# A change to a kernel

A Trainium2 kernel in raw Bass. Each change is traced through the code before it is run; then its result is given, and at the end why.

## The inputs

From the reference program:

~~~python
D_MODEL = 2048
BATCH = 1
SEQ = 512
DEPTH = 1
HEAD_DIM = 64
DIFF_HEADS = D_MODEL // 4 // (2 * HEAD_DIM)
FOX_HEADS = D_MODEL // 4 // HEAD_DIM
NSA_HEADS = D_MODEL // 2 // HEAD_DIM
NSA_GROUPS = 4
NSA_HPG = NSA_HEADS // NSA_GROUPS
CMP_BLOCK = 32
CMP_STRIDE = 16
CMP_HIDDEN = 256
SEL_BLOCK = 64
SEL_TOPK = 16
WINDOW = 512
QBLK = 128
NUM_BUCKETS = 32
MAX_DISTANCE = 128
N_GROUPS = 8
EXPERTS_PER_GROUP = 8
N_EXPERTS = N_GROUPS * EXPERTS_PER_GROUP
TOP_K_EXPERTS = 2
D_EXPERT = D_MODEL // 8
MOE_CHUNK = 128
RMS_EPS = 1e-6
NEG_INF = -1e30
SEL_FORCE = 1e4
D_IN = sum(SPLIT_SIZES)
D_MIX = DIFF_HEADS * 2 * HEAD_DIM + FOX_HEADS * HEAD_DIM + NSA_HEADS * HEAD_DIM
kernel_name = "hybrid_diff_fox_nsa_hmoe"
_drawn_inputs = setup_inputs
def setup_inputs(seed: int = 0) -> dict:
    key = jax.random.key(seed)
    ks = jax.random.split(key, 24)
    def nrm(k, shape, scale):
        return jax.random.normal(k, shape, jnp.float32) * scale
    return {
        "x": nrm(ks[0], (BATCH, SEQ, D_MODEL), 1.0),
        "ln1": 1.0 + nrm(ks[1], (DEPTH, D_MODEL), 0.02),
        "w_in": nrm(ks[2], (DEPTH, D_MODEL, D_IN), D_MODEL ** -0.5),
        "diff_lambda": nrm(ks[3], (DEPTH, 4, HEAD_DIM), 0.1),
        "diff_subln": 1.0 + nrm(ks[4], (DEPTH, 2 * HEAD_DIM), 0.02),
        "fox_bf": 1.0 + 3.0 * jax.random.uniform(ks[5], (DEPTH, FOX_HEADS), jnp.float32),
        "cmp_pos_k": nrm(ks[6], (DEPTH, CMP_BLOCK, HEAD_DIM), 0.1),
        "cmp_w1_k": nrm(ks[7], (DEPTH, CMP_BLOCK * HEAD_DIM, CMP_HIDDEN), (CMP_BLOCK * HEAD_DIM) ** -0.5),
        "cmp_w2_k": nrm(ks[8], (DEPTH, CMP_HIDDEN, HEAD_DIM), CMP_HIDDEN ** -0.5),
        "cmp_pos_v": nrm(ks[9], (DEPTH, CMP_BLOCK, HEAD_DIM), 0.1),
        "cmp_w1_v": nrm(ks[10], (DEPTH, CMP_BLOCK * HEAD_DIM, CMP_HIDDEN), (CMP_BLOCK * HEAD_DIM) ** -0.5),
        "cmp_w2_v": nrm(ks[11], (DEPTH, CMP_HIDDEN, HEAD_DIM), CMP_HIDDEN ** -0.5),
        "t5_table": nrm(ks[12], (NUM_BUCKETS, DIFF_HEADS + NSA_HEADS), 0.5),
        "w_out": nrm(ks[13], (DEPTH, D_MIX, D_MODEL), D_MIX ** -0.5),
        "ln2": 1.0 + nrm(ks[14], (DEPTH, D_MODEL), 0.02),
        "router_group_w": nrm(ks[15], (DEPTH, D_MODEL, N_GROUPS), D_MODEL ** -0.5),
        "router_group_b": nrm(ks[16], (DEPTH, N_GROUPS), 0.01),
        "router_expert_w": nrm(ks[17], (DEPTH, D_MODEL, N_EXPERTS), D_MODEL ** -0.5),
        "router_expert_b": nrm(ks[18], (DEPTH, N_EXPERTS), 0.01),
        "w_gate": nrm(ks[19], (DEPTH, N_EXPERTS, D_MODEL, D_EXPERT), D_MODEL ** -0.5),
        "w_up": nrm(ks[20], (DEPTH, N_EXPERTS, D_MODEL, D_EXPERT), D_MODEL ** -0.5),
        "w_down": nrm(ks[21], (DEPTH, N_EXPERTS, D_EXPERT, D_MODEL), D_EXPERT ** -0.5),
        "ln_f": 1.0 + nrm(ks[22], (D_MODEL,), 0.02),
    }
def setup_inputs(seed=0):
    import zlib
    import numpy as np
    out = dict(_drawn_inputs(seed))
    spreads = {}
    factors = {'diff_lambda': 8.0,
     'diff_subln': 13.616,
     'cmp_pos_k': 42.181,
     'router_group_b': 16.552,
     'router_expert_b': 27.818,
     'ln_f': 7.974,
     'cmp_w1_k': 2.998,
     'cmp_w2_k': 2.75,
     'cmp_pos_v': 4.65,
     'ln2': 5.193}
    for name, (base, spread) in spreads.items():
        noise = np.random.default_rng([zlib.crc32(name.encode()), seed]).standard_normal(out[name].shape)
        drawn = base * np.exp(spread * noise) if base else spread * noise
        out[name] = __import__('jax').numpy.asarray(drawn.astype(out[name].dtype))
    for name, factor in factors.items():
        out[name] = (out[name] * factor).astype(out[name].dtype)
    return out
~~~

## The kernel

This version passes the check below. Parts that the changes do not touch are left out, as marked.

~~~python
import math
from contextlib import ExitStack
import numpy as np
import concourse.bass as bass
from concourse import mybir
F32 = mybir.dt.float32
F32R = mybir.dt.float32r
BF16 = mybir.dt.bfloat16
I32 = mybir.dt.int32
U32 = mybir.dt.uint32
ALU = mybir.AluOpType
ACT = mybir.ActivationFunctionType
# ... lines 13 to 17 left out
KT = D // P
# ... lines 19 to 58 left out
C_ALL = C_ROWS + P
# ... lines 60 to 65 left out
STEPS = {"diff": DIFF_STEPS, "fox": FOX_STEPS, "nsa": NSA_STEPS}
UNITS = 4
assert DIFF_HEADS == UNITS and FOX_HEADS == 2 * UNITS and GROUPS == UNITS
HEADS = [(kind, u) for kind in ("diff", "fox", "nsa") for u in range(UNITS)]
ALL = [(g, kind, HEADS[g][1], pr, qb) for g in range(len(HEADS)) for kind, pr, qb in STEPS[HEADS[g][0]]]
START = [[step[0] for step in ALL].index(g) for g in range(len(HEADS))] + [len(ALL)]
FOX0, NSA0 = START[UNITS], START[2 * UNITS]
LOOK = 3
# ... lines 74 to 76 left out
def column_tiles():
    out = [(None, "misc", ((BF, FOX_HEADS), (CG, 3 * NSA_HEADS)))]
    out += [(None, "cmp", ((CKC + j * P, P),)) for j in range(4)]
    for g, (kind, u) in enumerate(HEADS):
        for name in UNIT_TILES[kind]:
            if kind == "nsa" and name in ("v", "k"):
                a, b = (CVS, CVW) if name == "v" else (CKS, CKW)
                pieces = ((a + u * HD, HD), (b + u * HD, HD))
            elif kind == "nsa":
                pieces = ((CQ + (2 * u + (name == "q1")) * P, P),)
            else:
                pieces = (({"diff": {"q": AQ, "k": AK, "v": AV}, "fox": {"q": BQ, "k": BK, "v": BV}}[kind][name] + u * P, P),)
            out.append((g, name, pieces))
    return out
COLUMNS = column_tiles()
ALL_TILES = len(COLUMNS)
FIRST = [[c[0] for c in COLUMNS].index(g) for g in range(len(HEADS))] + [ALL_TILES]
OUT_LIST = [(m, 1) for m in range(NT)] + [(m, c) for m in range(NT) for c in (2, 3, 0)]
OUT_PIECES = len(OUT_LIST)
LOADS = [len(c[2]) for c in COLUMNS] + OUT_PIECES * [1]
ALL_WEIGHTS = ALL_TILES + OUT_PIECES
LANDED = [16 * sum(LOADS[i] for i in range(n % RING, n + 1, RING)) for n in range(ALL_WEIGHTS)]
def stagings(n, on_act):
    g, name, _ = COLUMNS[n]
    if name == "cmp":
        return 0
    if name == "k":
        return int(HEADS[g][0] == "nsa") if on_act else 1
    if not on_act:
        return 0
    return 2 if name in ("v", "misc") else 1
STAGED_A = [sum(stagings(i, True) for i in range(n)) for n in range(ALL_TILES + 1)]
STAGED_V = [sum(stagings(i, False) for i in range(n)) for n in range(ALL_TILES + 1)]
TURNED = [sum(COLUMNS[i][1] in ("misc", "v") for i in range(n)) for n in range(ALL_TILES + 1)]
def fillings():
    out = [([], []) for _ in range(len(ALL))]
    for g in range(len(HEADS) - 1):
        lo, hi = max(START[g] - LOOK, 0), START[g + 1] - LOOK
        slots = [(n, half) for n in range(lo, hi) for half in range(2 if len(STEPS[HEADS[g][0]]) == NT else 1)]
        if len(slots) < 4:
            (n, half), last = slots[0], slots[-1]
            for i in range(FIRST[g + 1], FIRST[g + 2]):
                out[n][half].append((i, 0, KT, False))
                n, half = last
                if COLUMNS[i][1] == "v":
                    out[n][half].append((i, KT, KT, True))
            continue
        slots = slots[:-1]
        tiles = range(FIRST[g + 1], FIRST[g + 2])
        turns = sum(COLUMNS[i][1] == "v" for i in tiles)
        places, at = len(slots) - turns, 0
        for j, i in enumerate(tiles):
            parts = (j + 1) * places // len(tiles) - j * places // len(tiles)
            assert parts > 0
            for a in range(parts):
                n, half = slots[at]
                out[n][half].append((i, a * KT // parts, (a + 1) * KT // parts, False))
                at += 1
            if COLUMNS[i][1] == "v":
                n, half = slots[at]
                out[n][half].append((i, KT, KT, True))
                at += 1
        assert at == len(slots)
    return out
FILL = fillings()
def filling(n, half):
    return FILL[n][half]
OUT_FIRST = START[-2]
def out_group(n):
    return divmod(n - OUT_FIRST, NT) if 0 <= n - OUT_FIRST < NT * NT else None
def split_parts():
    places = [(n, half) for n in range(len(ALL)) for half in range(2)]
    begins, ends = {}, {}
    for z, (n, half) in enumerate(places):
        for tile, lo, hi, _ in FILL[n][half]:
            if lo == 0:
                begins[tile] = z
            if lo < hi == KT:
                ends[tile] = z
    out = {place: [] for place in places}
    for i in range(SPLIT_V, ALL_TILES):
        window = [z for z in range(ends[i - 2] + 1, begins[i]) if places[z][0] < NSA0 or places[z][1] == 1]
        window = window[:-1] if len(window) > 3 else window
        for part in range(4):
            out[places[window[part * len(window) // 4]]].append((i, part))
    return out
SPLIT_V = FIRST[9] + 1
SPLITS = split_parts()
CAP = 64
PASSES = T // CAP
PER = PER_GROUP
SLOTS = 6
CHUNKS = 3 * E_ALL
ONCE = (SLOTS,)
FAST_SLOTS = SLOTS + 1
HALF = PER // 2 * CAP
BANK_ORDER = (0, 2, 1, 3)
TURN4 = (0, 1, 2, 3) * 3 + (0, 2, 3, 0)
TURN3 = (0, 1, 2) * 5 + (0,)
def last_user(turn, j):
    return max((i for i in range(j) if turn[i] == turn[j]), default=None)
assert 2 * CAP == P and CHUNKS % SLOTS == 0 and PER % 2 == 0
def slot_of(n):
    return None if n in ONCE else n if n < SLOTS else (n - len(ONCE)) % FAST_SLOTS
def loads_before(n):
    return sum(slot_of(i) == slot_of(n) for i in range(n))
SLOT_LOADS = [sum(slot_of(i) == s for i in range(CHUNKS - 3)) for s in range(FAST_SLOTS)]
OUT_OF_RANGE = 4096
def constants():
    c = np.zeros((P, C_ALL), np.float32)
    p = np.arange(P)
    c[:, C_IDENT:C_IDENT + P] = np.eye(P, dtype=np.float32)
    c[:, C_TRI:C_TRI + TRI_W] = p[:, None] <= np.arange(TRI_W)[None, :] - 3 * P
    rel = 2 * P - 1 - np.arange(STRIP)
    half = BUCKETS // 2
    n = np.maximum(rel, 0)
    nf = np.maximum(n, half).astype(np.float32)
    large = half + (np.log(nf / np.float32(half)) / np.float32(math.log(MAX_DISTANCE / half))
                    * np.float32(BUCKETS - half)).astype(np.int32)
    bucket = np.where(n < half, n, np.minimum(large, BUCKETS - 1))
    strip = np.zeros((BUCKETS + 1, STRIP), np.float32)
    seen = rel >= 0
    strip[bucket[seen], np.arange(STRIP)[seen]] += 1.0
    strip[BUCKETS - 1, seen] -= 1.0
    strip[BUCKETS, ~seen] = 1.0
    c[:BUCKETS + 1, C_BUCKET:C_BUCKET + STRIP] = strip
    t = np.arange(T).reshape(NT, P)
    end = CMP_STRIDE * np.arange(CMP_PAD) + CMP_BLOCK - 1
    valid = (end[None, None, :] <= t[:, :, None]) & (np.arange(CMP_PAD) < N_CMP)
    c[:, C_CMASK:C_CANY] = np.where(valid, 0.0, NEG).transpose(1, 0, 2).reshape(P, -1)
    c[:, C_CANY:C_DIAG] = valid.any(-1).T
# ... lines 208 to 212 left out
class Chain:
# ... lines 214 to 221 left out
    def __call__(self, ins):
        ins.then_inc(self.sem, 1)
        self.local += 1
        if self.reg is None:
# ... lines 226 to 238 left out
ALL_STEPS = len(ALL)
VALUES = [sum(step[1] != "cmp" for step in ALL[:n]) for n in range(ALL_STEPS + 1)]
V_COPIES = [sum(step[1] not in ("cmp", "diff") for step in ALL[:n]) for n in range(ALL_STEPS + 1)]
OUTS = [sum(step[1] in ("diff", "fox", "win", "both") for step in ALL[:n]) for n in range(ALL_STEPS + 1)]
def hybrid_block_moe_kernel(nc, x_in, ln1, w_in, diff_lambda, diff_subln, fox_bf, cmp_pos_k, cmp_w1_k,
# ... lines 244 to 246 left out
    with ExitStack() as ctx:
# ... lines 248 to 256 left out
        KB = 256
# ... lines 258 to 303 left out
        hi = region(MIX0 + 16 * KB, KT, P, memory=rounded)
        lo = region(MIX0 + 24 * KB, KT, P, memory=rounded)
# ... lines 306 to 508 left out
        def _(sp):
# ... lines 510 to 524 left out
            def load(n):
# ... lines 526 to 528 left out
                for col, width in COLUMNS[n][2]:
# ... lines 530 to 586 left out
            for n in range(ALL_TILES, ALL_WEIGHTS):
# ... lines 588 to 594 left out
                if n == ALL_TILES + NT + RING + 1:
                    sp.wait_ge(out_done, OUTS[ALL_STEPS])
# ... lines 597 to 660 left out
        def _(pool):
# ... lines 662 to 723 left out
        def _(pe):
# ... lines 725 to 738 left out
            def project_half(tokens, lo, hi):
                for k in range(lo, hi):
# ... lines 741 to 755 left out
            def project(n, out, lo, hi, width=P):
                if lo == 0 and n < SPLIT_V:
                    pe.wait_ge(w_split, n + 1)
                elif lo == 0:
                    pe.wait_ge(w_split_v, n - SPLIT_V + 1)
                high, low = w_high[n % 2], w_low[n % RING]
                for k in range(lo, hi):
                    for i, (w, h) in enumerate(((high, hT_high), (low, hT_high), (high, hT_low))):
                        ins = mm(out, w[:, k, 0:width], h[:, k, :], start=k == 0 and i == 0, stop=k == KT - 1 and i == 2)
                if hi == KT:
                    ins.then_inc(projected, 1)
            def project_unit(n, lo, hi):
                if lo == 0:
# ... lines 769 to 771 left out
                project(n, PJ[:], lo, hi)
# ... lines 773 to 826 left out
            def scores(n):
                g, kind, u, pr, qb = ALL[n]
                par, q, keys = n % 2, q_live[g % 2], k_live[g % 2]
                if n == START[g]:
                    pe.wait_ge(staged_a, STAGED_A[FIRST[g + 1]])
                    pe.wait_ge(staged_v, STAGED_V[FIRST[g + 1]])
                if n >= 2:
                    pe.wait_ge(exp_done, n - 1)
                for half in range(2):
                    rows = slice(half * HD, (half + 1) * HD)
                    cols = slice(qb * P, (qb + 1) * P)
                    if kind == "cmp":
                        for p2 in range(2):
                            ins = mm(S[:, par, half, p2 * CMP_PAD:(p2 + 1) * CMP_PAD], q[p2][rows, cols],
                                     kcT[rows, u, :], start=True, stop=True)
                    elif kind != "both":
                        W = (qb + 1) * P
                        ins = mm(S[:, par, half, 0:W], q[pr][rows, cols], keys[kind == "win"][rows, 0:W],
                                 start=True, stop=True)
                if kind == "both":
                    W = (qb + 1) * P
                    for win in range(2):
                        for half in range(2):
                            rows = slice(half * HD, (half + 1) * HD)
                            ins = mm(S[:, par, half, win * W:(win + 1) * W], q[pr][rows, cols], keys[win][rows, 0:W],
                                     start=True, stop=True)
                ins.then_inc(scores_ready, 1)
            def transpose_probs(n):
                g, kind, u, pr, qb = ALL[n]
# ... lines 856 to 858 left out
                else:
                    for half in range(1 if kind == "diff" else 2):
                        for kb in range((qb + 1) * (2 if kind == "both" else 1)):
                            ins = nc.tensor.transpose(PT[:, half, kb * P:(kb + 1) * P],
                                                      probs[:, n % 2, half, kb * P:(kb + 1) * P], ident)
                ins.then_inc(transposed, 1)
            def values(n):
                g, kind, u, pr, qb = ALL[n]
                par, v = n % 2, v_live[g % 3]
                pe.wait_ge(pT_copied_a, n + 1)
                pe.wait_ge(pT_copied_v, V_COPIES[n + 1])
                if kind == "cmp":
                    return
                if n == 0:
                    pe.wait_ge(cmp_ready, 1)
                if n >= 2:
                    pe.wait_ge(out_done, OUTS[n - 1])
                if kind == "diff":
                    for kb in range(qb + 1):
                        ins = mm(O[:, par, 0, :], pT[:, 0, kb * P:(kb + 1) * P], v[:, kb, :],
                                 start=kb == 0, stop=kb == qb)
                else:
                    if kind in ("slc", "both"):
                        mm(O[:, pr, 0, :], vblk[:, u, pr * P:(pr + 1) * P], cmp_pT, start=True, stop=False)
                    blocks = [(part, kb) for part in (("slc", "win") if kind == "both" else (kind,)) for kb in range(qb + 1)]
                    for j, (part, kb) in enumerate(blocks):
                        for half in range(2):
                            rows = slice(half * HD, (half + 1) * HD)
                            cols = {"fox": rows, "slc": slice(0, HD), "win": slice(HD, P)}[part]
                            o = O[rows, par if kind == "fox" else pr, 0, :]
                            ins = mm(o, v[:, kb, cols], pT[:, half, j * P:(j + 1) * P],
                                     start=kind == "fox" and kb == 0, stop=part != "slc" and kb == qb)
                ins.then_inc(outs_ready, 1)
            def fill(n, half):
                for tile, lo, hi, turns in filling(n, half):
                    if lo < hi:
                        project_unit(tile, lo, hi)
                    if turns:
                        turn(tile)
            def piece(n):
                return [w[:].rearrange("p k n -> p (k n)").rearrange("p (k n) -> p k n", k=4)
                        for w in (w_high[n % 2], w_low[n % RING])]
            def out_products(out, n, t, first, last):
                c, (w_hi, w_lo) = OUT_LIST[n - ALL_TILES][1], piece(n)
                for i in range(4):
                    for k, (a, b) in enumerate(((mixT_high_r, w_hi), (mixT_high_r, w_lo), (mixT_low_r, w_hi))):
                        ins = mm(out, a[:, 4 * c + i, t * P:(t + 1) * P], b[:, i, :],
                                 start=first and i == 0 and k == 0, stop=last and i == 3 and k == 2)
                return ins
            def fill_out(n):
                if out_group(n) is None:
                    return
                m, t = out_group(n)
                if m == 0 and t == 0:
                    pe.wait_ge(staged_a, STAGED_A[ALL_TILES])
                    pe.wait_ge(staged_v, STAGED_V[ALL_TILES])
                    pe.wait_ge(mix_low, 1)
                else:
                    pe.wait_ge(part_added, NT * m + t)
                if t == 0:
# ... lines 919 to 928 stand in the diff
                transpose_probs(n)
                fill(n, 1)
                if n + LOOK < ALL_STEPS:
                    scores(n + LOOK)
            values(ALL_STEPS - 1)
            diff_banks = (PT[:, 0, :], PT[:, 1, :], PJ[:], Oflat)
            turn_banks = (PT[:, 0, :], PT[:, 1, :], Oflat, S[:, 0, 0, :])
            def turn_tile(t):
                for j in range(4):
                    g = 4 * t + j
                    if g >= 4:
                        pe.wait_ge(x2_copied, g - 3)
                    if j == 0:
                        pe.wait_ge(wo_added, NT * (NT - 1) + t + 1)
                    for i in range(4):
                        ins = nc.tensor.transpose(turn_banks[j][:, i * P:(i + 1) * P], x_sb[:, t, 4 * j + i:D:KT], ident)
                    ins.then_inc(x2_transposed, 1)
            pe.wait_ge(diff_ready, 1)
            for u in range(UNITS):
                if u == UNITS - 1:
                    pe.wait_ge(out_done, OUTS[ALL_STEPS])
                for t in range(NT):
                    ins = nc.tensor.transpose(diff_banks[u][:, t * P:(t + 1) * P], diff_rows[:, t, u * P:(u + 1) * P],
                                              ident)
                ins.then_inc(diff_turned, 1)
            for m in range(NT):
                for j in range(3):
                    n = ALL_TILES + NT + 3 * m + j
                    c = OUT_LIST[n - ALL_TILES][1]
                    pe.wait_ge(w_split, SPLIT_V + n - ALL_TILES + 1)
                    if c > 0:
                        pe.wait_ge(mix_low, c)
                    else:
                        pe.wait_ge(diff_low, UNITS)
                    for t in range(NT):
                        if j == 0 and m >= 1:
                            pe.wait_ge(wo_added, NT * (m - 1) + t + 1)
                        ins = out_products(S[:, t // 2, t % 2, :], n, t, j == 0, j == 2)
                        if j == 2:
                            ins.then_inc(wo_ready, 1)
                    if j < 2:
                        ins.then_inc(projected, 1)
            R = N_GROUPS + E_ALL
            def add_logits(t):
                pe.wait_ge(x2_copied, 4 * t + 4)
                for k in range(KT):
                    ins = mm(PJ[:, t * R:(t + 1) * R], hT[:, k, t * P:(t + 1) * P], rw_sb[:, k, :],
                             start=k == 0, stop=k == KT - 1)
                return ins
            pe.wait_ge(rw_ready, 1)
            turn_tile(0)
            for t in range(1, NT):
                turn_tile(t)
                add_logits(t - 1)
            add_logits(NT - 1).then_inc(logits_ready, 1)
            def place_rows(c):
                pe.wait_ge(row_hot_ready, c + 1)
                fence(c)
                for t in range(NT):
                    ins = mm(acc[:, 2, 0:2 * N_GROUPS], row_hot[:, t, :], placed[:, t, :], start=t == 0, stop=t == NT - 1)
# ... lines 989 to 1030 left out
            def pick_half(g, h):
# ... lines 1032 to 1037 left out
                for j in range(KT):
# ... lines 1039 to 1042 left out
                    if i is not None:
                        pe.wait_ge(xT_v if i % 2 else xT_a, copies_ahead(0, g) + h * 8 + i // 2 + 1)
                    slots = pick[:, h * HALF:(h + 1) * HALF]
                    mm(place[turn[j]][:, 0:HALF], hi[:, j, :], slots, start=True, stop=False)
                    mm(place[turn[j]][:, 0:HALF], lo[:, j, :], slots, start=False, stop=True).then_inc(picked, 1)
            def pick_rows(c, g, first):
# ... lines 1049 to 1055 left out
                for j in range(KT):
# ... lines 1057 to 1060 left out
                    if i is not None:
                        pe.wait_ge(xT_v if i % 2 else xT_a, copies_ahead(c, g) + (i // 2 + 1))
                    fence(c, g)
                    mm(place[TURN4[j]], hi[:, j, :], pick, start=True, stop=False)
                    mm(place[TURN4[j]], lo[:, j, :], pick, start=False, stop=True).then_inc(picked, 1)
            def chunk_landed(c, g, e8, kind):
                slot = (3 * e8 + kind) % SLOTS
                before = (c - 1) * (CHUNKS // SLOTS) + g * (3 * PER // SLOTS) + (SLOT_LOADS[slot] + (3 * e8 + kind) // SLOTS)
                if isinstance(c, int):
# ... lines 1070 to 1073 left out
                    slot, before = slot_of(n), loads_before(n)
                if not ends_all(c, g, e8):
                    pe.wait_ge(ex_in[slot], before * 16 + 16)
# ... lines 1077 to 1182 left out
        def _(act):
# ... lines 1184 to 1194 left out
            def round_after(n):
                if n + 2 < ALL_WEIGHTS:
                    round_tile(n + 2)
# ... lines 1198 to 1220 left out
            def take_out(n):
                g, name, _ = COLUMNS[n]
# ... lines 1223 to 1238 left out
                else:
                    ins = fn(q_live[g % 2][name == "q1"], unit0.get(n, PJ[:]), ACT.Copy, scale=SIGN[kind] * SCALE)
                ins.then_inc(staged_a, 1)
            def take_turned(n):
                g = COLUMNS[n][0]
# ... lines 1244 to 1249 left out
            take_out(0)
            round_after(0)
            act.wait_ge(strip_ready, 1)
            fn(strip_sb[0:T5_HEADS, :], Oflat[0:T5_HEADS, 0:STRIP], ACT.Copy, scale=-1.0).then_inc(strip_copied, 1)
            def copy_kv(j):
                act.wait_ge(projected, 2 + j)
                for e in range(2):
                    ins = fn(kv2[0:HD, 2 * j + e, :], S[e * HD:(e + 1) * HD, j // 2, j % 2, :], ACT.Copy)
                ins.then_inc(kv_copied_a, 1)
                round_after(1 + j)
            copy_kv(0)
            act.wait_ge(turned, 1)
            fn(fg[:].rearrange("p t n -> p (t n)"), PJ[:, 0:NT * MISC], ACT.Copy).then_inc(staged_a, 1)
            act.wait_ge(staged_a, 2)
            fn(gates, fg[:, :, FOX_HEADS:], ACT.Exp, scale=-1.0).then_inc(g_exp, 1)
            copy_kv(1)
            act.wait_ge(f_in, 1)
            fn(fz[:, 1], fz[:, 0], ACT.Abs).then_inc(f_exp, 1)
            act.wait_ge(f_exp, 1)
            fn(fz[:, 1], fz[:, 1], ACT.Exp, scale=-1.0).then_inc(f_exp, 1)
            act.wait_ge(f_exp, 2)
            fn(fz[:, 1], fz[:, 1], ACT.Ln, bias=1.0).then_inc(f_log, 1)
            copy_kv(2)
            copy_kv(3)
            V0, Q0, K0 = range(FIRST[0], FIRST[1])
            take_out(V0)
            round_after(V0)
            take_turned(V0)
            take_out(Q0)
            round_after(Q0)
            act.wait_ge(cum_turned, 1)
            fn(negc_sb[0:FOX_HEADS, :], PT[0:FOX_HEADS, 1, :], ACT.Copy, scale=-1.0).then_inc(cum_copied_a, 1)
            act.wait_ge(gelu_in, 1)
            fn(gl_a, gl_a, ACT.Tanh, scale=math.sqrt(2 / math.pi)).then_inc(gelu_tanh, 1)
            act.wait_ge(projected, K0 + 1)
            round_after(K0)
            def exps(n):
                g, kind, u, pr, qb = ALL[n]
                par = n % 2
                act.wait_ge(max_ready, n + 1)
                if n >= 2:
                    act.wait_ge(transposed, n - 1)
                if kind == "cmp":
                    ins = fn(probs[:, par, 0, 0:P].rearrange("p (h n) -> p h n", h=2), S[:, par, :, 0:2 * CMP_PAD],
                             ACT.Exp, scale=-1.0)
                elif kind == "both":
                    W = (qb + 1) * P
                    for half in range(2):
                        for win in range(2):
                            keys = slice(win * W, (win + 1) * W)
                            ins = fn(probs[:, par, half, keys], S[:, par, half, keys], ACT.Exp,
                                     bias=nmx_both[:, par, half, win:win + 1], scale=SIGN[kind],
                                     accum_out=rsum_both[:, par, half, win:win + 1])
                else:
                    for half in range(2):
                        ins = fn(probs[:, par, half, 0:(qb + 1) * P], S[:, par, half, 0:(qb + 1) * P], ACT.Exp,
                                 bias=nmx[:, par, half:half + 1], scale=SIGN[kind], accum_out=rsum[:, par, half:half + 1])
                ins.then_inc(exp_done, 1)
            def copy_pT(n):
                kind, qb = ALL[n][1], ALL[n][4]
# ... lines 1310 to 1322 stand in the diff
                if kind in ("cmp", "slc"):
                    return
                act.wait_ge(outs_ready, VALUES[n + 1])
                if kind == "diff":
                    ins = fn(diff_rows[:, qb, u * P:(u + 1) * P], O[:, n % 2, 0, :], ACT.Copy)
                elif kind == "fox":
                    ins = fn(mixT[:, UNITS + u, cols], O[:, n % 2, 0, :], ACT.Copy)
                else:
                    ins = fn(mixT[:, 2 * UNITS + 2 * u + pr, cols], O[:, pr, 0, :], ACT.Copy)
                ins.then_inc(out_done, 1)
            def round_mix(c):
                act.wait_ge(out_done, OUTS[START[4 * c] if c < 3 else ALL_STEPS])
                fn(mixT_high_r[:, 4 * c:4 * c + 4, :], mixT[:, 4 * c:4 * c + 4, :], ACT.Copy).then_inc(mix_high, 1)
            exps(0)
            exps(1)
            for n in range(ALL_STEPS):
                after_fill(n, 0)
                if n >= 1:
                    out_copy(n - 1)
# ... lines 1342 to 1347 stand in the diff
                if n == NSA0:
                    root(dss, NT + 1)
                if n == START[-2] - LOOK:
                    act.wait_ge(projected, ALL_TILES)
                    round_mix(1)
                if n == START[-2] + 7:
                    round_mix(2)
            out_copy(ALL_STEPS - 1)
            round_mix(3)
            for u, bank in enumerate((PT[:, 0, :], PT[:, 1, :], PJ[:], Oflat)):
                act.wait_ge(diff_turned, u + 1)
                fn(mixT_high_r[:, u, :], bank, ACT.Copy).then_inc(diff_high, 1)
            for n in range(ALL_TILES + NT, ALL_TILES + NT + 2):
                round_after(n)
            turn_banks = (PT[:, 0, :], PT[:, 1, :], Oflat, S[:, 0, 0, :])
            def turn_copy(g):
                t, j = divmod(g, 4)
                act.wait_ge(x2_transposed, g + 1)
                fn(hT[:, 4 * j:4 * j + 4, t * P:(t + 1) * P], turn_banks[j].rearrange("p (a b) -> p a b", a=4), ACT.Copy)\
                    .then_inc(x2_copied, 1)
            for m in range(NT):
                for t in range(NT):
                    act.wait_ge(wo_added, NT * m + t + 1)
                    n = NT * m + t
                    if n >= 3:
                        act.wait_ge(row2_sum, n - 2)
                    fn(sq[n % 3], x_sb[:, t, m * T:(m + 1) * T], ACT.Square, accum_out=ss2[:, t, m:m + 1])\
                        .then_inc(row2_sum, 1)
                    if m == NT - 1 and t == NT - 2:
                        for g in range(4):
                            turn_copy(g)
                for n in range(ALL_TILES + NT + 3 * m + 2, ALL_TILES + NT + 3 * m + 5):
                    round_after(n)
            for g in range(4, 4 * NT):
                turn_copy(g)
                if g == 4 + NT:
                    for t in range(NT):
                        root(ss[:, t:t + 1], NT + 2 + t)
            act.wait_ge(g_max, 1)
            fn(g_tmp[:, 1], g_tmp[:, 0], ACT.Exp).then_inc(g_exped, 1)
            def split_high(c, g, i, b, q):
                if q == 0:
                    act.wait_ge(xg_in[b], (c * (N_GROUPS // 2) + i) * 16 + 16)
                rows = xg[b].rearrange("r (p k) -> r k p", k=KT)
                fn(hi[:, 4 * q:4 * q + 4, :], rows[:, 4 * q:4 * q + 4, :], ACT.Copy,
                   scale=row_rstd[:, bass.ds(g, 1)]).then_inc(split_a, 1)
            def copy_picked(c, g, first):
                place = first_banks if first else whole_banks
                for j in range(0, KT, 2):
                    act.wait_ge(picked, picks_ahead(c, g) + (j + 1))
                    fn(xT[:, :, j, :], place[TURN4[j]].rearrange("p (h s) -> p h s", h=2), ACT.Copy, scale=ln2_sb[:, j:j + 1])\
                        .then_inc(xT_a, 1)
            def copy_half(g, h):
                place, turn = half_places(g, h)
                for j in range(0, KT, 2):
                    act.wait_ge(picked, picks_ahead(0, g) + h * KT + j + 1)
                    fn(xT[:, 0, j, :], place[turn[j]][:, 0:HALF], ACT.Copy, scale=ln2_sb[:, j:j + 1]).then_inc(xT_a, 1)
            def square_rows(c, g, b):
                done = c * N_GROUPS + g
                for n, q in enumerate(BANK_ORDER):
                    act.wait_ge(acc_added, done * NT + (n + 1))
# ... lines 1409 to 1464 left out
        def _(dve):
# ... lines 1466 to 1527 left out
            def take_out(n):
                g, name, _ = COLUMNS[n]
# ... lines 1530 to 1537 left out
                else:
                    ins = v.tensor_copy(k_live[g % 2][0], unit0.get(n, PJ[:]))
# ... lines 1540 to 1561 left out
            def row_max(n):
                g, kind, u, pr, qb = ALL[n]
# ... lines 1564 to 1608 left out
            def normalise(n):
                g, kind, u, pr, qb = ALL[n]
                par, W = n % 2, (qb + 1) * P
                dve.wait_ge(exp_done, n + 1)
                p1, p2 = probs[:, par, 0, 0:W], probs[:, par, 1, 0:W]
                if kind == "cmp":
                    pr4 = probs[:, par, 0, 0:P].rearrange("p (h u n) -> p h u n", h=2, u=2)
                    link(v.tensor_reduce(csum, pr4, AX_X, ALU.add))
                    g4 = gates[:, qb, u * 4:u * 4 + 4].rearrange("p (u h) -> p h u", h=2)
                    link(v.reciprocal(csum, csum))
                    link(v.scalar_tensor_tensor(ccoef, g4, consts[:, C_CANY + qb:C_CANY + qb + 1], csum,
                                                ALU.mult, ALU.mult))
                    ins = v.tensor_tensor(pr4, pr4, bcast(ccoef, 3, CMP_PAD), ALU.mult)
                elif kind == "diff":
                    link(v.reciprocal(rinv[:, par, :], rsum[:, par, :]))
                    link(v.tensor_scalar(p2, p2, rinv[:, par, 1:2], neglam, ALU.mult, ALU.mult))
                    ins = v.scalar_tensor_tensor(p1, p1, rinv[:, par, 0:1], p2, ALU.mult, ALU.add)
                elif kind == "both":
                    link(v.reciprocal(rinv_both[:, par], rsum_both[:, par]))
                    for half in range(2):
                        for win in range(2):
                            p = probs[:, par, half, win * W:(win + 1) * W]
                            gate = NSA_HEADS * (1 + win) + u * 4 + pr * 2 + half
                            ins = v.tensor_scalar(p, p, rinv_both[:, par, half, win:win + 1], gates[:, qb, gate:gate + 1],
                                                  ALU.mult, ALU.mult)
                else:
                    c = rinv[:, par, :]
                    link(v.reciprocal(c, rsum[:, par, :]))
                    which = NSA_HEADS * (1 if kind == "slc" else 2) + u * 4 + pr * 2
                    for half, p in enumerate((p1, p2)):
                        if kind == "fox":
                            ins = v.tensor_scalar(p, p, c[:, half:half + 1], None, ALU.mult)
                        else:
                            ins = v.tensor_scalar(p, p, c[:, half:half + 1], gates[:, qb, which + half:which + half + 1],
                                                  ALU.mult, ALU.mult)
                ins.then_inc(normed, 1)
            def copy_pT(n):
                kind, qb = ALL[n][1], ALL[n][4]
                if kind not in ("cmp", "diff"):
                    dve.wait_ge(transposed, n + 1)
                    w = (qb + 1) * P * (2 if kind == "both" else 1)
                    v.tensor_copy(pT[:, 1, 0:w], PT[:, 1, 0:w]).then_inc(pT_copied_v, 1)
            def split_quarters(n, half):
                for tile, part in SPLITS[n, half]:
                    if part == 0:
                        dve.wait_ge(w_rounded, tile + 1)
                    ks = slice(4 * part, 4 * part + 4)
                    ins = v.tensor_tensor(w_low[tile % RING][:, ks, :], ring[tile % RING][:, ks, :],
                                          w_high[tile % 2][:, ks, :].bitcast(F32), ALU.subtract)
                    if part == 3:
                        ins.then_inc(w_split_v, 1)
            md = diff_rows.rearrange("p t (h d) -> p t h d", h=DIFF_HEADS)
            def diff_squares(t):
                link(v.tensor_tensor(squares, md[:, t], md[:, t], ALU.mult))
                link(v.tensor_reduce(dss[:, t * 4:(t + 1) * 4], squares, AX_X, ALU.add))
            def diff_scale(t):
                link(v.tensor_tensor(md[:, t], md[:, t], bcast(drs[:, t * 4:(t + 1) * 4], 2, 2 * HD), ALU.mult))
                link(v.tensor_tensor(md[:, t], md[:, t], bcast(subln_sb, 1, DIFF_HEADS), ALU.mult))
            def after_fill(n, half):
                for tile, lo, hi, turns in filling(n, half):
                    if lo < hi == KT:
                        take_out(tile)
            def add_part(n):
                if out_group(n) is None:
                    return
                m, t = out_group(n)
                if m == 0 and t == 0:
                    dve.wait_ge(x_back, 16 * NT)
                dve.wait_ge(part_ready, NT * m + t + 1)
                xs = x_sb[:, t, m * T:(m + 1) * T]
                v.tensor_tensor(xs, xs, PJ[:], ALU.add).then_inc(part_added, 1)
            row_max(0)
# ... lines 1681 to 1693 stand in the diff
                if n == FOX0 + 2:
                    dve.wait_ge(out_done, OUTS[FOX0])
                if n in range(FOX0 + 2, NSA0, 4):
                    diff_squares((n - FOX0) // 4)
                if n == NSA0 - 1:
                    v.tensor_scalar(dss, dss, 1.0 / (2 * HD), EPS, ALU.mult, ALU.add).then_inc(ms_ready, 1)
                if n == NSA0 + 1:
                    dve.wait_ge(root_ready, NT + 1)
                    link(v.reciprocal(drs, dss))
                if n in range(NSA0 + 2, NSA0 + 2 + NT):
                    diff_scale(n - NSA0 - 2)
                if n == NSA0 + 2 + NT:
                    dve.sem_inc(diff_ready, 1)
            for u, bank in enumerate((PT[:, 0, :], PT[:, 1, :], PJ[:], Oflat)):
                dve.wait_ge(diff_high, u + 1)
                if u == 0:
                    dve.wait_ge(diff_turned, UNITS)
                v.tensor_tensor(mixT_low_r[:, u, :], bank, mixT_high_r[:, u, :].bitcast(F32), ALU.subtract)\
                    .then_inc(diff_low, 1)
            def add_out(m, t):
                dve.wait_ge(wo_ready, NT * m + t + 1)
                xs = x_sb[:, t, m * T:(m + 1) * T]
                v.tensor_tensor(xs, xs, S[:, t // 2, t % 2, :], ALU.add).then_inc(wo_added, 1)
            for m in range(NT):
                if m == NT - 2:
                    dve.wait_ge(rw_in, 32)
                    v.tensor_tensor(rw_sb, rw_sb, bcast(ln2_sb, 2, N_GROUPS + E_ALL), ALU.mult).then_inc(rw_ready, 1)
                for t in range(NT):
                    add_out(m, t)
            for t in range(NT):
                dve.wait_ge(row2_sum, NT * (NT - 1) + t + 1)
                link(v.tensor_reduce(ss[:, t:t + 1], ss2[:, t:t + 1, :], AX_X, ALU.add))
                v.tensor_scalar(ss[:, t:t + 1], ss[:, t:t + 1], 1.0 / D, EPS, ALU.mult, ALU.add).then_inc(ms_ready, 1)
            dve.wait_ge(root_ready, 2 * NT + 1)
            link(v.reciprocal(rstd, ss))
            dve.wait_ge(logits_ready, 1)
            R = N_GROUPS + E_ALL
            link(v.tensor_tensor(logits, PJ[:, 0:NT * R].rearrange("p (t r) -> p t r", t=NT), bcast(rstd, 2, R), ALU.mult))
            link(v.tensor_tensor(logits, logits, bcast(rb_sb, 1, NT), ALU.add))
            g_log, e_all = logits[:, :, 0:N_GROUPS], logits[:, :, N_GROUPS:]
            g_m, g_sum, g_c, d12, ex, v1, v2, one_e, p_g, c1 = [r_tmp[:, j] for j in (0, 1, 2, 3, 4, 5, 6, 7, 8, 9)]
            def is_best(vals, best, cands, n):
                link(v.tensor_reduce(best, vals, AX_X, ALU.max))
                link(v.tensor_tensor(cands, vals, bcast(best, 2, n), ALU.is_equal))
            def first_of(onehot, cands, order, tmp, n):
                link(v.tensor_tensor(cands, cands, bcast(order, 1, NT), ALU.mult))
                link(v.tensor_reduce(tmp, cands, AX_X, ALU.max))
                link(v.tensor_tensor(onehot, cands, bcast(tmp, 2, n), ALU.is_equal))
            g_hot = g_tmp[:, 3]
            is_best(g_log, g_m, g_tmp[:, 2], N_GROUPS)
            first_of(g_hot, g_tmp[:, 2], revi[:, 0:N_GROUPS], g_c, N_GROUPS)
            v.tensor_copy(group_hot[:], g_hot).then_inc(group_ready, 1)
            v.tensor_tensor(g_tmp[:, 0], g_log, bcast(g_m, 2, N_GROUPS), ALU.subtract).then_inc(g_max, 1)
            v.tensor_tensor(placed[:, :, 0:N_GROUPS], g_hot, bcast(tok_m[:], 2, N_GROUPS), ALU.mult)
            v.tensor_tensor(placed[:, :, N_GROUPS:], g_hot, bcast(rstd, 2, N_GROUPS), ALU.mult)
            link(v.tensor_scalar(g_tmp[:, 4], g_hot, -2.0 * NEG, NEG, ALU.mult, ALU.add))
            link(v.tensor_tensor(e_log.rearrange("p t (g e) -> p t g e", g=N_GROUPS),
                                 e_all.rearrange("p t (g e) -> p t g e", g=N_GROUPS),
                                 bcast(g_tmp[:, 4], 3, PER_GROUP), ALU.min))
            dve.wait_ge(cums_ready, 1)
# ... lines 1754 to 1770 left out
            def split_low(c, g, i, b, q):
# ... lines 1772 to 1775 left out
                v.scalar_tensor_tensor(lo[:, 4 * q:4 * q + 4, :], rows[:, 4 * q:4 * q + 4, :], row_rstd[:, bass.ds(g, 1)],
                                       hi[:, 4 * q:4 * q + 4, :].bitcast(F32), ALU.mult, ALU.subtract).then_inc(split_v, 1)
# ... lines 1778 to 1923 left out
def kernel(**inputs):
# ... lines 1925 to 1928 left out
    for name in _INS:
        a = np.ascontiguousarray(inputs[name])
        arrays[f"in_{name}"] = a
        args.append(nc.dram_tensor(f"in_{name}", a.shape, mybir.dt.from_np(a.dtype), kind="ExternalInput").ap())
    arrays["table"] = constants()
    args.append(nc.dram_tensor("table", (P, C_ALL), F32, kind="ExternalInput").ap())
# ... lines 1935 to 1938 left out
~~~

## The check

Each version is built for the chip and then run in the instruction-level simulator with its race detector on. The run must end, and the outputs must be finite and agree with the reference within bounds. A version can fail by a data race, a semaphore race, a deadlock, NaN or inf, wrong values, a read of memory that it has not written, or a refusal by the build. The simulator fills memory that was never written with NaN and refuses most reads of bytes that still belong to an earlier tile. The race detector takes semaphore waits and drains, with what follows from them, as order. Queue order serves between TensorE's matmuls and transposes, except in the row-tile case below; on another engine it does not order a compute instruction's write after an earlier compute instruction's read, whatever the distance. It also counts as data races, when nothing orders them, two engines on one PSUM bank and 32-partition quadrant, reads included; two matmuls from different row tiles of one tiling mode into one bank and quadrant; and two Pool instructions in which different Q7 cores both read or both write the same 16 partitions, the cores being counted from each operand's start partition. A wait on an engine's compute instruction covers its earlier compute instructions. Most reads of SBUF or PSUM bytes last written under another tensor's name are refused, padding included.

## Change 1, to the kernel above

~~~diff
--- before.py
+++ after.py
@@ -919,10 +919,13 @@
                     pe.wait_ge(w_split, SPLIT_V + m + 1)
                 ins = out_products(PJ[:], ALL_TILES + m, t, True, True)
                 ins.then_inc(part_ready, 1)
-            for n in range(LOOK):
+            for n in range(LOOK - 1):
                 scores(n)
+            fill(0, 0)
+            scores(LOOK - 1)
             for n in range(ALL_STEPS):
-                fill(n, 0)
+                if n > 0:
+                    fill(n, 0)
                 fill_out(n)
                 if n >= 1:
                     values(n - 1)
@@ -1310,13 +1313,17 @@
                 act.wait_ge(transposed, n + 1)
                 w = P if kind == "cmp" else (qb + 1) * P * (2 if kind == "both" else 1)
                 fn(cmp_pT if kind == "cmp" else pT[:, 0, 0:w], PT[:, 0, 0:w], ACT.Copy).then_inc(pT_copied_a, 1)
+            finished = []
             def after_fill(n, half):
                 for tile, lo, hi, turns in filling(n, half):
                     if lo < hi == KT:
                         take_out(tile)
-                        round_after(tile)
+                        finished.append(tile)
                     if turns:
                         take_turned(tile)
+            def round_finished():
+                while finished:
+                    round_after(finished.pop(0))
             def out_copy(n):
                 g, kind, u, pr, qb = ALL[n]
                 cols = slice(qb * P, (qb + 1) * P)
@@ -1342,6 +1349,7 @@
                 copy_pT(n)
                 if n + 2 < ALL_STEPS:
                     exps(n + 2)
+                round_finished()
                 after_fill(n, 1)
                 if out_group(n) is not None and out_group(n)[1] == NT - 1:
                     round_after(ALL_TILES + out_group(n)[0])
@@ -1681,13 +1689,16 @@
             row_max(1)
             normalise(0)
             for n in range(ALL_STEPS):
-                after_fill(n, 0)
+                ends_k = any(COLUMNS[tile][1] == "k" and lo < hi == KT for tile, lo, hi, _ in filling(n, 0))
+                if n + 2 < ALL_STEPS:
+                    row_max(n + 2)
                 add_part(n)
                 split_quarters(n, 0)
-                if n + 2 < ALL_STEPS:
-                    row_max(n + 2)
+                if ends_k:
+                    normalise(n + 1)
+                    after_fill(n, 0)
                 copy_pT(n)
-                if n + 1 < ALL_STEPS:
+                if not ends_k and n + 1 < ALL_STEPS:
                     normalise(n + 1)
                 after_fill(n, 1)
                 split_quarters(n, 1)
~~~

### Trace

**Step 1. The hunks in order.**
- PE prologue: `scores(0)`, `scores(1)`, `fill(0, 0)`, `scores(2)`. In the loop, `fill(n, 0)` runs only for n > 0. It touches PJ, S, w_high, w_low, w_split, projected and scores_ready.
- ACT `after_fill`: `round_after(tile)` becomes `finished.append(tile)`, and a new `round_finished` drains the list. It touches ring, w_high and w_rounded.
- ACT loop: `round_finished()` is placed after `exps(n + 2)` and before `after_fill(n, 1)`.
- DVE loop: `row_max(n + 2)` moves to the front. `after_fill(n, 0)` runs only when a "k" tile ends in half 0, and then after `normalise(n + 1)`. It touches max_ready, normed, staged_v, k_live and PJ.

**Step 2. The PE hoist.** Do `fill(0, 0)` and its consumers still meet? `exps(0)` and `exps(1)` need only `row_max(0)` and `row_max(1)`, which need `scores(0)` and `scores(1)`, both issued before the fill. ACT then enters `after_fill(0, 0)` and waits for the projection that PE has issued. DVE's `row_max(2)` needs `scores(2)`, which follows the fill. For tile 8 the fill needs w_split, and tile 8 was rounded by `round_after(Q0)` before the loop. The hoist waits on nothing later than itself.

**Step 3. The DVE skip of `after_fill(n, 0)`.** Is a staging lost when `ends_k` is false? `stagings(n, False)` gives 1 only for "k" (and 0 for "cmp", "v", "q" and "misc"), so tiles of other names owe no staged_v increment. The middle of DVE's `take_out` is left out, but this count agrees with skipping it. When "k" ends in half 0, the call still runs in the same iteration n, and `scores(START[g])` that waits for staged_v is at PE iteration START[g] − 3, while the fillings stop at START[g] − 4. `normalise(n + 1)` waits for exp_done of n + 2, that is `exps(n + 1)`, which ACT issued in iteration n − 1 (or in the prologue). No cycle arises from this part.

**Step 4. `row_max(n + 2)` at the front.** It needs scores_ready n + 3, from `scores(n + 2)`, which PE issues at the end of iteration n − 1 (in the prologue for n = 0). PE does not need DVE's iteration n for it. It now stands before both `split_quarters` calls of the iteration, so `exps(n + 2)` can go before DVE waits for w_rounded in `split_quarters(n, 1)`, as the deferred rounding requires. That wait closes for split tiles: a tile that ends at (m, 1) is rounded on ACT in iteration m + 1, after `copy_pT(m + 1)`, whose transposes need `normalise(m + 1)` of DVE iteration m, already issued.

**Step 5. The rounding schedule by number.** `COLUMNS` starts with misc (0) and four cmp tiles (1 to 4). `V0, Q0, K0 = range(FIRST[0], FIRST[1])` says three tiles for a diff unit, so V0 = 5, Q0 = 6, K0 = 7, unit 1 holds 8, 9, 10, and unit 2 starts at 11. `round_after(n)` calls `round_tile(n + 2)`. The prologue covers: after 0, tile 2; after 1 to 4, tiles 3 to 6; after 5, 6 and 7, tiles 7, 8 and 9. Inside the loop, finishing tile 8 must round 10, finishing 9 must round 11, and finishing 10 must round 12.

**Step 6. The first fillings.** `DIFF_STEPS` is left out. The diff steps are one per `qb`, since `diff_rows[:, qb, ...]` is written once per step and qb runs over NT = 4 blocks, so START[1] = 4 and START[2] = 8. For g = 0: lo = 0, hi = 4 − 3 = 1, slots (0,0) and (0,1), fewer than 4. The short branch gives FILL[0][0] = [(8, 0, 16)] and FILL[0][1] = [turn of 8, (9, 0, 16), (10, 0, 16)]. For g = 1: n from 1 to 4, eight slots, seven kept, one turn, six places, two parts per tile. So (11, 0, 8) stands at (1,0), (11, 8, 16) at (1,1), the turn at (2,0), tile 12 at (2,1) and (3,0), tile 13 at (3,1) and (4,0).

**Step 7. Iteration 0 on ACT.** `after_fill(0, 0)` takes out tile 8 and sets finished = [8]. `copy_pT(0)` waits for transposed 1, which PE reaches before `fill(0, 1)`. `exps(2)` waits for max_ready 3, from `row_max(2)` in DVE's iteration 0. `round_finished()` then rounds tile 10, in time for PE's `fill(0, 1)`. Next `after_fill(0, 1)` takes the turned tile 8, takes out 9 and passes 10, leaving finished = [9, 10]. No drain follows in this iteration: the lines after it are only the `out_group` test, false here, and the NSA0, START[-2] tests, also false.

**Step 8. Iteration 1: can tile 11 be rounded in time?** PE begins iteration 1 with `fill(1, 0)`, hence `project(11, PJ[:], 0, 8)`. There lo == 0 and 11 < SPLIT_V, so PE stands at `pe.wait_ge(w_split, n + 1)`, that is 12. w_split counts tiles whose low part is made from the rounded high part. Its producer is in left-out lines, but a split needs w_high of tile 11, and the only printed call that rounds 11 is `round_after(9)`, now in the list.

ACT in iteration 1 runs `after_fill(1, 0)`, which does nothing because hi = 8 is not KT. Then comes `out_copy(0)`: `act.wait_ge(outs_ready, VALUES[n + 1])`, value 1. That increment is from `values(0)`, which PE issues in iteration 1 after `fill(1, 0)`. Even past that, `copy_pT(1)` needs transposed 2 from `transpose_probs(1)`, also behind the fill. Only afterwards comes `round_finished()`.

So PE waits for w_split 12, which needs `round_tile(11)`; ACT reaches that only after outs_ready 1; outs_ready 1 comes from PE behind its own wait. The cycle is closed. Each engine issues its stream in order, and the Trainium skill states strict FIFO for ScalarE and program order for MATMULs, so neither passes its wait.

**Step 9. Was the cycle there before?** The old `after_fill(0, 1)` called `round_after(9)` at the end of iteration 0, needing only PE's `fill(0, 1)`. Tile 11 was therefore rounded before ACT met `out_copy(0)`. The deferral alone creates the cycle.

**Step 10. The other units.** At g = 1, tile 12 ends at (3,0) and rounds 14 in iteration 3, for a start at (5,0). Tile 13 ends at (4,0) and rounds 15 in iteration 4. Tile 11 ends at (1,1), rounding 13 in iteration 2, for a start at (3,1). These have slack, so the bunched slot (0,1) is the one place where the deferral is too late.

**Step 11. Weighing.** No data hazard stands ahead of the stall: the deferred rounding only moves a write of w_high later, after the same projected wait. The stall comes on every schedule in the second iteration, on semaphore waits of raw queues. The forecast is a deadlock of PE at w_split 12 and ACT at outs_ready 1. What remains uncertain is the left-out producer of w_split and the left-out step list.

Verdict before the run: it deadlocks (chance of passing: 4 in 100).

### Result

The version deadlocked.

~~~text
DeadlockException: Deadlock detected!
simulate(): machine quiescent with 66 timeline(s) still parked — deadlock:
  core 0 I-119: parked on SemWait { wait: SyncWait { sync_type: semaphore, id: 130, ant_name: Some("projected"), wait_mode: sem_ge_imm, wait_value: Some(12), wait_reg: None }, receive_overhead_ns: 0 }
  core 0 I-13426: parked on SemWait { wait: SyncWait { sync_type: semaphore, id: 163, ant_name: Some("outs_ready"), wait_mode: sem_ge_imm, wait_value: Some(1), wait_reg: None }, receive_overhead_ns: 8 }
  core 0 I-16258: parked on SemWait { wait: SyncWait { sync_type: semaphore, id: 156, ant_name: Some("scores_ready"), wait_mode: sem_ge_imm, wait_value: Some(5), wait_reg: None }, receive_overhead_ns: 7 }
[cut]
~~~

## Trying a fix

Step 8 found it: ACT's outs_ready 1 is `out_copy(0)`; projected 12 (likely a load) lacks tile 11; scores_ready 5 is likely `row_max(4)`. PE's w_split wait is cut. Half-1 finishes need rounding before the next `out_copy`; draining after `after_fill(n, 1)` keeps half-0 deferral.

~~~diff
--- before.py
+++ after.py
@@ -1352,4 +1352,5 @@
                 round_finished()
                 after_fill(n, 1)
+                round_finished()
                 if out_group(n) is not None and out_group(n)[1] == NT - 1:
                     round_after(ALL_TILES + out_group(n)[0])
~~~

Tiles 11 and 12 are now rounded at the end of ACT's iteration 0, after tiles 9 and 10 were projected, so `fill(1, 0)` can start before `out_copy(0)`. Half-0 finishes still wait until after `exps(n + 2)`, whose suppliers precede that half's dependants. Rounding order and count stay. The remaining risk is a race hidden until now: DVE skips `take_out` in half 0, and its left-out lines may hold a wait that something relied on. Chance of passing: 82 in 100.

The patched version passed the check.

The run confirms that draining after half 1 cures the cycle, with the PE hoist and DVE reordering in place; the patched version was not run on a chip. It gives up deferral to the next iteration for every half-1 finish. "Half-1 finishes need rounding before the next `out_copy`" is too broad: of tiles 9 and 10 only 9 does, since 10 rounds tile 12, which begins at (2,1). The load as projected's waiter was guessed. "DVE skips `take_out` in half 0" is too broad as well: where a "k" tile ends in half 0, `ends_k` is true and the call still runs, after `normalise(n + 1)`.

## Why change 1 failed

Two in-order queues deadlock when each one's wait needs an instruction behind the other's wait. The rule comes from the code: the drain stood behind `out_copy(0)`, whose supplier `values(0)` stands behind PE's `fill(1, 0)`. Before the change, `round_after(9)` ran inside `after_fill(0, 1)`, ahead of that wait. The Trainium skill's page on debugging hangs lists unsatisfiable semaphore waits as a cause, so a chip would hang too (not run).

The trace in hindsight. Step 8 decided it, on the slot table of step 6 and the list contents of step 7. One sentence of step 4 is wrong as worded: when a tile ends at (m, 1), it is the tile two later that is rounded in iteration m + 1, as `round_tile(n + 2)` and step 5 have it; the verdict does not rest on it. Step 8 took the w_split producer, and step 6 the four diff steps, from left-out lines; the result agrees with both, though PE's wait is not printed. The patched version settles that the rounding time was the fault, and that the PE hoist and DVE reordering of steps 2 to 4 pass in the simulator beside it.

To carry over. When work that feeds another engine is deferred to a later drain, list for each item when its consumer begins and which waits the drain now stands behind. Check first the slot where several tiles end together.
